# A change to a kernel

A Trainium2 kernel in Tile. Each change is traced through the code before it is run; then its result is given, and at the end why.

## The inputs

From the reference program:

~~~python
D_MODEL = 2048
BATCH = 1
SEQ = 512
DEPTH = 1
CHUNK = 64
D_CONV = 1024
CONV_WIDTH = 31
N_HEADS = 16
HEAD_DIM = 64
D_ATTN = N_HEADS * HEAD_DIM
IDX_HEADS = 16
IDX_DIM = 64
TOPK_MAX = 256
Q_BLOCK = 128
N_BRANCH = 2
D_FF = -(-8 * D_MODEL // (3 * 256)) * 256
EPS = 1e-6
SZ_GLU = 2 * D_CONV
SZ_IQ = IDX_HEADS * IDX_DIM
SZ_GATE = N_BRANCH * D_MODEL
OFF_1 = SZ_GLU
OFF_2 = OFF_1 + D_ATTN
OFF_3 = OFF_2 + D_ATTN
OFF_4 = OFF_3 + D_ATTN
OFF_5 = OFF_4 + SZ_IQ
OFF_6 = OFF_5 + IDX_DIM
OFF_7 = OFF_6 + IDX_HEADS
D_IN = OFF_7 + SZ_GATE
kernel_name = "hybrid_conformer_dsa_block"
_drawn_inputs = setup_inputs
def setup_inputs(seed: int = 0) -> dict:
    key = jax.random.key(seed)
    ks = jax.random.split(key, 20)
    f32 = jnp.float32
    def nrm(k, shape, fan_in, gain=1.0):
        return jax.random.normal(k, shape, f32) * (gain * fan_in ** -0.5)
    def ones_noise(k, shape):
        return 1.0 + 0.05 * jax.random.normal(k, shape, f32)
    L = DEPTH
    return {
        "x": jax.random.normal(ks[0], (BATCH, SEQ, D_MODEL), f32),
        "c": jax.random.normal(ks[1], (BATCH, D_MODEL), f32),
        "w_ada": nrm(ks[2], (L, D_MODEL, 6 * D_MODEL), D_MODEL, 0.5),
        "b_ada": 0.02 * jax.random.normal(ks[3], (L, 6 * D_MODEL), f32),
        "g_pre_mix": ones_noise(ks[4], (L, D_MODEL)),
        "w_in": nrm(ks[5], (L, D_MODEL, D_IN), D_MODEL),
        "w_dw": nrm(ks[6], (L, CONV_WIDTH, D_CONV), CONV_WIDTH),
        "b_dw": 0.02 * jax.random.normal(ks[7], (L, D_CONV), f32),
        "g_conv_ln": ones_noise(ks[8], (L, D_CONV)),
        "b_conv_ln": 0.02 * jax.random.normal(ks[9], (L, D_CONV), f32),
        "w_conv_out": nrm(ks[10], (L, D_CONV, D_MODEL), D_CONV),
        "w_attn_out": nrm(ks[11], (L, D_ATTN, D_MODEL), D_ATTN),
        "w_o": nrm(ks[12], (L, D_MODEL, D_MODEL), D_MODEL),
        "g_post_mix": ones_noise(ks[13], (L, D_MODEL)),
        "g_pre_ffn": ones_noise(ks[14], (L, D_MODEL)),
        "w_gate": nrm(ks[15], (L, D_MODEL, D_FF), D_MODEL),
        "w_up": nrm(ks[16], (L, D_MODEL, D_FF), D_MODEL),
        "w_down": nrm(ks[17], (L, D_FF, D_MODEL), D_FF),
        "g_post_ffn": ones_noise(ks[18], (L, D_MODEL)),
    }
def setup_inputs(seed=0):
    import zlib
    import numpy as np
    out = dict(_drawn_inputs(seed))
    spreads = {}
    factors = {'b_dw': 5.749,
     'g_conv_ln': 3.823,
     'b_conv_ln': 8.0,
     'g_post_mix': 3.674,
     'g_pre_ffn': 2.867,
     'g_post_ffn': 4.09}
    for name, (base, spread) in spreads.items():
        noise = np.random.default_rng([zlib.crc32(name.encode()), seed]).standard_normal(out[name].shape)
        drawn = base * np.exp(spread * noise) if base else spread * noise
        out[name] = __import__('jax').numpy.asarray(drawn.astype(out[name].dtype))
    for name, factor in factors.items():
        out[name] = (out[name] * factor).astype(out[name].dtype)
    return out
~~~

## The kernel

This version passes the check below.

~~~python
from contextlib import ExitStack
import concourse.bass as bass
import concourse.tile as tile
from concourse import mybir
from concourse.masks import make_identity
from concourse._compat import with_exitstack
F32 = mybir.dt.float32
F32R = mybir.dt.float32r
AF = mybir.ActivationFunctionType
ALU = mybir.AluOpType
P = 128
D = 2048
S = 512
KT = D // P
NB = S // P
DC = 1024
DA = 1024
HEADS = 16
HD = 64
CW = 31
TOPK = 128
FF = 5632
EPS = 1e-6
OFF_Q = 2048
OFF_K = 3072
OFF_V = 4096
OFF_QI = 5120
OFF_GA = 6224
OFF_GB = 8272
NEG = -3.0e38
USED = -3.4e38
AHEAD = 4000
@with_exitstack
def block_kernel(ctx: ExitStack, tc, x, c, w_ada, b_ada, g_pre_mix, w_in, w_dw, b_dw,
                 g_conv_ln, b_conv_ln, w_conv_out, w_attn_out, w_o, g_post_mix,
                 g_pre_ffn, w_gate, w_up, w_down, g_post_ffn, out):
    nc = tc.nc
    x, out = x[0], out[0]
    w_ada, w_in, w_conv_out, w_attn_out, w_o, w_gate, w_up, w_down = (
        w[0] for w in (w_ada, w_in, w_conv_out, w_attn_out, w_o, w_gate, w_up, w_down))
    def rows(w):
        return w.rearrange("(t p) n -> p t n", p=P)
    ada_r, win_r, wc_r, wa_r, wo_r, wg_r, wu_r, wd_r = (
        rows(w) for w in (w_ada, w_in, w_conv_out, w_attn_out, w_o, w_gate, w_up, w_down))
    const = ctx.enter_context(tc.tile_pool(name="const", bufs=1))
    wp = ctx.enter_context(tc.tile_pool(name="wp", bufs=3))
    big = ctx.enter_context(tc.tile_pool(name="big", bufs=1))
    wk = ctx.enter_context(tc.tile_pool(name="wk", bufs=1))
    ps = ctx.enter_context(tc.tile_pool(name="ps", bufs=1, space=bass.MemoryType.PSUM))
    dram = ctx.enter_context(tc.tile_pool(name="dram", bufs=1, space=bass.MemoryType.DRAM))
    def big_a(name, dt):
        return big.tile([P, 8192], dt, tag="A", bufs=2, name=name)
    def pair(name):
        return ps.tile([P, 2, 512], F32, tag="M", bufs=2, name=name)
    def single(name):
        return ps.tile([P, 512], F32, tag="S", bufs=4, name=name)
    def work(name, dt=F32, n=512):
        return wk.tile([P, n], dt, tag="work", bufs=5, name=name)
    def chan(name):
        return wk.tile([P, S + CW - 1], F32, tag="u", bufs=9, name=name)
    def tiny(name, n):
        return wk.tile([P, n], F32, tag="tiny", bufs=8, name=name)
    def load(parts):
        raw = wp.tile([P, 1024], F32, tag="raw", name="raw")
        used = 0
        for src, n in parts:
            dst = raw[:, used:used + n]
            if len(src.shape) == 3:
                dst = dst.rearrange("p (a b) -> p a b", a=src.shape[1])
            elif len(src.shape) == 4:
                dst = dst.rearrange("p (a b c) -> p a b c", a=src.shape[1], b=src.shape[2])
            nc.sync.dma_start(dst, src)
            used += n
        return raw, used
    def halves(hi, lo, src):
        nc.scalar.activation(hi, src, AF.Copy)
        nc.vector.tensor_sub(lo, src, hi.bitcast(F32))
    def weights(parts):
        with tc.high_priority(offset=AHEAD):
            raw, n = load(parts)
            hi = wp.tile([P, 1024], F32R, tag="hi", name="whi")
            lo = wp.tile([P, 1024], F32R, tag="lo", name="wlo")
            halves(hi[:, :n], lo[:, :n], raw[:, :n])
        return hi, lo
    def mm3(o, sh, sl, mh, ml, start, stop):
        nc.tensor.matmul(o, sh, mh, start=start, stop=False)
        nc.tensor.matmul(o, sh, ml, start=False, stop=False)
        nc.tensor.matmul(o, sl, mh, start=False, stop=stop)
    ident = const.tile([P, P], F32, name="ident")
    make_identity(nc, ident)
    ones = const.tile([P, P], F32, name="ones")
    nc.vector.memset(ones, 1.0)
    mhalf = const.tile([P, 4], F32, name="mhalf")
    nc.vector.memset(mhalf, -0.5)
    def rstd(dst, ss, n, cols):
        nc.vector.tensor_scalar(dst, ss, 1.0 / n, EPS, op0=ALU.mult, op1=ALU.add)
        nc.gpsimd.tensor_tensor(dst, dst, mhalf[:, :cols], ALU.pow)
    row_a = work("row_a", n=512)
    row_b = work("row_b", n=512)
    nc.gpsimd.dma_start(row_a[0:96, :P], b_ada[0].rearrange("(r p) -> r p", p=P))
    nc.gpsimd.dma_start(row_a[96:112, :P], c[0].rearrange("(r p) -> r p", p=P))
    nc.gpsimd.dma_start(row_a[112:128, :P], g_pre_mix[0].rearrange("(r p) -> r p", p=P))
    nc.gpsimd.dma_start(row_b[0:16, :P], g_pre_ffn[0].rearrange("(r p) -> r p", p=P))
    nc.gpsimd.dma_start(row_b[16:24, :P], g_conv_ln[0].rearrange("(r p) -> r p", p=P))
    nc.gpsimd.dma_start(row_b[24:32, :P], b_conv_ln[0].rearrange("(r p) -> r p", p=P))
    nc.gpsimd.dma_start(row_b[32:40, :P], b_dw[0].rearrange("(r p) -> r p", p=P))
    taps = w_dw[0].rearrange("t (j p) -> (t j) p", p=P)
    nc.gpsimd.dma_start(row_b[0:124, 128:256], taps[0:124])
    nc.gpsimd.dma_start(row_b[0:124, 256:384], taps[124:248])
    col_a = const.tile([P, P], F32, name="col_a")
    col_b = const.tile([P, 40], F32, name="col_b")
    wdw = const.tile([P, 248], F32, name="wdw")
    tp = single("tp_small")
    nc.tensor.transpose(tp[:, 0:128], row_a[:, :P], ident)
    nc.tensor.transpose(tp[:, 128:168], row_b[0:40, :P], ident[:40, :40])
    nc.tensor.transpose(tp[:, 168:292], row_b[0:124, 128:256], ident[:124, :124])
    nc.tensor.transpose(tp[:, 292:416], row_b[0:124, 256:384], ident[:124, :124])
    nc.vector.tensor_copy(col_a, tp[:, 0:128])
    nc.vector.tensor_copy(col_b, tp[:, 128:168])
    nc.vector.tensor_copy(wdw, tp[:, 168:416])
    g1c = col_a[:, 112:128]
    g2c = col_b[:, 0:16]
    gcc, bcc, bdc = col_b[:, 16:24], col_b[:, 24:32], col_b[:, 32:40]
    cs = const.tile([P, KT], F32, name="cs")
    nc.scalar.activation(cs, col_a[:, 96:112], AF.Silu)
    nc.vector.tensor_scalar_add(col_a[:, 16:32], col_a[:, 16:32], 1.0)
    nc.vector.tensor_scalar_add(col_a[:, 64:80], col_a[:, 64:80], 1.0)
    scale1 = const.tile([P, KT], F32, name="scale1")
    shift1 = const.tile([P, KT], F32, name="shift1")
    scale2 = const.tile([P, KT], F32, name="scale2")
    shift2 = const.tile([P, KT], F32, name="shift2")
    def ada_sum(which, c0, n, row=None):
        acc = work("ada_acc", n=512)
        per = 1024 // n
        for t0 in range(0, KT, per):
            raw, _ = load([(ada_r[:, t0:t0 + per, which * D + c0:which * D + c0 + n], 1024)])
            r3 = raw.rearrange("p (a b) -> p a b", a=per)
            for i in range(per):
                t = t0 + i
                if t == 0:
                    nc.vector.tensor_scalar_mul(acc[:, :n], r3[:, i], cs[:, 0:1])
                else:
                    nc.vector.scalar_tensor_tensor(acc[:, :n], r3[:, i], cs[:, t:t + 1],
                                                   acc[:, :n], ALU.mult, ALU.add)
        return acc
    def ada_cols(acc, n, dst):
        for j in range(n // P):
            nc.tensor.matmul(dst[:, j:j + 1], acc[:, j * P:(j + 1) * P], ones[:, 0:1],
                             start=True, stop=True)
    xnT = big.tile([P, KT, S], F32, tag="Z", name="xnT")
    xw = big.tile([P, 8192], F32, tag="T", name="xw")
    for b in range(NB):
        xb = xw[:, (b % 3) * D:(b % 3 + 1) * D]
        for q in range(2):
            nc.sync.dma_start(xb[:, q * 1024:(q + 1) * 1024],
                              x[b * P:(b + 1) * P, q * 1024:(q + 1) * 1024])
        ss = tiny("ss", 1)
        nc.scalar.activation(xw[:, 3 * D:4 * D], xb, AF.Square, accum_out=ss)
        r = tiny("r", 1)
        rstd(r, ss, D, 1)
        nc.vector.tensor_scalar_mul(xb, xb, r)
        for k0 in range(0, KT, 8):
            tpx = pair("tpx")
            for k in range(8):
                nc.tensor.transpose(tpx[:, k // 4, (k % 4) * P:(k % 4 + 1) * P],
                                    xb[:, (k0 + k) * P:(k0 + k + 1) * P], ident)
            nc.scalar.activation(
                xnT[:, k0:k0 + 8, b * P:(b + 1) * P],
                tpx.rearrange("p a (k s) -> p (a k) s", k=4), AF.Copy)
    h_hi = big_a("h_hi", F32R).rearrange("p (k s) -> p k s", k=KT)
    h_lo = big_a("h_lo", F32R).rearrange("p (k s) -> p k s", k=KT)
    st = [pair("st0"), pair("st1")]
    st = [st[0][:, 0], st[0][:, 1], st[1][:, 0], st[1][:, 1], single("st2"), single("st3"),
          single("st4")]
    for k0 in range(0, KT, 2):
        acc_s = ada_sum(1, k0 * P, 256)
        acc_b = ada_sum(0, k0 * P, 256)
        ac = single("ac")
        ada_cols(acc_s, 256, ac[:, 0:2])
        ada_cols(acc_b, 256, ac[:, 2:4])
        nc.vector.tensor_add(scale1[:, k0:k0 + 2], ac[:, 0:2], col_a[:, 16 + k0:18 + k0])
        nc.vector.tensor_mul(scale1[:, k0:k0 + 2], scale1[:, k0:k0 + 2], g1c[:, k0:k0 + 2])
        nc.vector.tensor_add(shift1[:, k0:k0 + 2], ac[:, 2:4], col_a[:, k0:k0 + 2])
        for k in (k0, k0 + 1):
            nc.scalar.activation(xnT[:, k], xnT[:, k], AF.Identity, bias=shift1[:, k:k + 1],
                                 scale=scale1[:, k:k + 1])
            halves(h_hi[:, k], h_lo[:, k], xnT[:, k])
            raw, n = load([(win_r[:, k, OFF_QI + 256:OFF_GA], OFF_GA - OFF_QI - 256)])
            whi = wp.tile([P, 1024], F32R, tag="hi", name="whi")
            wlo = wp.tile([P, 1024], F32R, tag="lo", name="wlo")
            halves(whi[:, :n], wlo[:, :n], raw[:, :n])
            for j, o in enumerate(st):
                m = min(P, n - j * P)
                mm3(o[:m], whi[:, j * P:j * P + m], wlo[:, j * P:j * P + m],
                    h_hi[:, k], h_lo[:, k], k == 0, k == KT - 1)
    idx = big.tile([P, 8192], F32, tag="T", name="idx")
    qiT = idx[:, 0:4096].rearrange("p (t s) -> p t s", t=8)
    kiT = idx[:, 4096:4608]
    wiT = idx[:, 4608:5120]
    for j in range(6):
        if j % 2:
            nc.vector.tensor_copy(qiT[:, 2 + j], st[j])
        else:
            nc.scalar.activation(qiT[:, 2 + j], st[j], AF.Copy)
    nc.scalar.activation(kiT[0:64], st[6][0:64], AF.Copy)
    nc.scalar.activation(kiT[64:128], st[6][0:64], AF.Copy)
    nc.scalar.activation(wiT[0:16], st[6][64:80], AF.Copy)
    wi = const.tile([P, NB, 16], F32, name="wi")
    wps = single("wps")
    for b in range(NB):
        nc.tensor.transpose(wps[:, b * 16:(b + 1) * 16], wiT[0:16, b * P:(b + 1) * P],
                            ident[:16, :16])
    nc.scalar.activation(wi.rearrange("p b h -> p (b h)"), wps[:, :64], AF.Copy,
                         scale=(HD ** -0.5) * (HEADS ** -0.5))
    def proj_pair(parts_of, klen, sh, sl, name):
        pm = pair(name)
        for k0 in range(0, klen, 4):
            whi, wlo = weights(parts_of(k0))
            for kk in range(4):
                k = k0 + kk
                for j in range(2):
                    lo_col = parts_of.col(kk, j)
                    mm3(pm[:, j], whi[:, lo_col:lo_col + P], wlo[:, lo_col:lo_col + P],
                        sh[:, k], sl[:, k], k == 0, k == klen - 1)
        return pm
    class Adjacent:
        def __init__(self, w, c0):
            self.w, self.c0 = w, c0
        def __call__(self, k0):
            return [(self.w[:, k0:k0 + 4, self.c0:self.c0 + 256], 1024)]
        def col(self, kk, j):
            return kk * 256 + j * P
    class Apart:
        def __init__(self, *srcs):
            self.srcs = srcs
        def __call__(self, k0):
            return [(w[:, k0:k0 + 4, c0:c0 + P], 512) for w, c0 in self.srcs]
        def col(self, kk, j):
            return j * 512 + kk * P
    pm = proj_pair(Adjacent(win_r, OFF_QI), KT, h_hi, h_lo, "qi01")
    for j in range(2):
        nc.scalar.activation(qiT[:, j], pm[:, j], AF.Copy)
    vz = big.tile([P, 8192], F32, tag="Z", name="vz")
    vv = vz[:, 0:4096].rearrange("p (b n) -> p b n", b=NB)
    qk = [vz[:, 4096 + 1024 * i:4096 + 1024 * (i + 1)].rearrange("p (a s) -> p a s", a=2)
          for i in range(2)]
    bias, pos = [], 6144
    for b in range(NB):
        bias.append(vz[:, pos:pos + (b + 1) * P])
        pos += (b + 1) * P
    nc.vector.memset(bias[0], 0.0)
    nc.vector.memset(bias[0][0:64, 64:128], NEG)
    def score_head(b, h):
        n = (b + 1) * P
        t, r0 = h // 2, (h % 2) * 64
        sp = single("score")
        nc.tensor.matmul(sp[:, :n], qiT[r0:r0 + 64, t, b * P:(b + 1) * P],
                         kiT[r0:r0 + 64, :n], start=True, stop=True)
        rel = work("rel")
        nc.scalar.activation(rel[:, :n], sp[:, :n], AF.Relu)
        if h == 0:
            nc.vector.tensor_scalar_mul(bias[b], rel[:, :n], wi[:, b, h:h + 1])
        else:
            nc.vector.scalar_tensor_tensor(bias[b], rel[:, :n], wi[:, b, h:h + 1], bias[b],
                                           ALU.mult, ALU.add)
    def pick(b):
        nc.vector.memset(bias[b][0:64, b * P + 64:(b + 1) * P], NEG)
        for _ in range(TOPK // 8):
            m8 = tiny("m8", 8)
            nc.vector.max(m8, bias[b])
            nc.vector.match_replace(bias[b], m8, bias[b], USED)
        nc.vector.tensor_scalar(bias[b], bias[b], USED, NEG, op0=ALU.not_equal, op1=ALU.mult)
    units = [(score_head, (b, h)) for b in range(1, NB) for h in range(HEADS)]
    scoring = []
    for i, u in enumerate(units):
        scoring.append(u)
        if i % HEADS == HEADS - 1:
            scoring.append((pick, (u[1][0],)))
    u_t, conv_t = [], []
    def conv(i):
        acc = chan("conv")
        u = u_t[i]
        nc.vector.tensor_scalar(acc[:, :S], u[:, 0:S], wdw[:, i:i + 1], bdc[:, i:i + 1],
                                op0=ALU.mult, op1=ALU.add)
        for t in range(1, CW):
            nc.vector.scalar_tensor_tensor(acc[:, :S], u[:, t:t + S],
                                           wdw[:, t * 8 + i:t * 8 + i + 1], acc[:, :S],
                                           ALU.mult, ALU.add)
        conv_t.append(acc[:, :S])
    done = 0
    for i in range(8):
        pm = proj_pair(Apart((win_r, i * P), (win_r, DC + i * P)), KT, h_hi, h_lo, "glu")
        sg = work("sg")
        nc.scalar.activation(sg, pm[:, 1], AF.Sigmoid)
        u = chan("u")
        nc.vector.memset(u[:, :CW - 1], 0.0)
        nc.vector.tensor_mul(u[:, CW - 1:], pm[:, 0], sg)
        u_t.append(u)
        upto = len(scoring) * (i + 1) // 8
        for f, a in scoring[done:upto]:
            f(*a)
        done = upto
        if i >= 6:
            conv(i - 6)
    for g in range(2):
        pv = pair("v_p")
        banks = [pv[:, 0], pv[:, 1], single("v_s"), single("v_s")]
        for k0 in range(0, KT, 2):
            whi, wlo = weights([(win_r[:, k0:k0 + 2, OFF_V + g * 512:OFF_V + (g + 1) * 512], 1024)])
            for kk in range(2):
                k = k0 + kk
                for b in range(NB):
                    mm3(banks[b], h_hi[:, k, b * P:(b + 1) * P], h_lo[:, k, b * P:(b + 1) * P],
                        whi[:, kk * 512:(kk + 1) * 512], wlo[:, kk * 512:(kk + 1) * 512],
                        k == 0, k == KT - 1)
        for b in range(NB):
            nc.scalar.activation(vv[:, b, g * 512:(g + 1) * 512], banks[b], AF.Copy)
        conv(2 + 2 * g)
        conv(3 + 2 * g)
    att = big.tile([P, 2, 8, S], F32R, tag="T", name="att")
    def attend(j, b, qT, kT):
        n = (b + 1) * P
        o2 = tiny("o2", P)
        for i in range(2):
            h, r0 = 2 * j + i, i * 64
            lg = single("lg")
            nc.tensor.matmul(lg[:, :n], qT[r0:r0 + 64, b * P:(b + 1) * P], kT[r0:r0 + 64, :n],
                             start=True, stop=True)
            pr = work("pr")
            nm = tiny("nm", 1)
            nc.vector.tensor_tensor_reduce(pr[:, :n], lg[:, :n], bias[b], -(HD ** -0.5), 3.4e38,
                                           ALU.add, ALU.min, nm)
            rs = tiny("rs", 1)
            nc.scalar.activation(pr[:, :n], pr[:, :n], AF.Exp, bias=nm, scale=-1.0, accum_out=rs)
            rr = tiny("rr", 1)
            nc.vector.reciprocal(rr, rs)
            pt = single("pt")
            for kb in range(b + 1):
                nc.tensor.transpose(pt[:, kb * P:(kb + 1) * P], pr[:, kb * P:(kb + 1) * P], ident)
            pT = work("pT")
            nc.scalar.activation(pT[:, :n], pt[:, :n], AF.Copy)
            po = single("po")
            for kb in range(b + 1):
                nc.tensor.matmul(po[:, :HD], pT[:, kb * P:(kb + 1) * P],
                                 vv[:, kb, h * HD:(h + 1) * HD], start=kb == 0, stop=kb == b)
            nc.vector.tensor_scalar_mul(o2[:, i * HD:(i + 1) * HD], po[:, :HD], rr)
        ot = single("ot")
        nc.tensor.transpose(ot[:, :P], o2, ident)
        halves(att[:, 0, j, b * P:(b + 1) * P], att[:, 1, j, b * P:(b + 1) * P], ot[:, :P])
    def layer_norm():
        mp = single("mp")
        for i in range(8):
            nc.tensor.matmul(mp, ones, conv_t[i], start=i == 0, stop=i == 7)
        mean = work("mean")
        nc.scalar.activation(mean, mp, AF.Copy, scale=1.0 / DC)
        for i in range(8):
            nc.vector.tensor_sub(conv_t[i], conv_t[i], mean)
        for i in range(8):
            sq = work("sq")
            nc.scalar.activation(sq, conv_t[i], AF.Square)
            vpi = single("vpi")
            for b in range(NB):
                nc.tensor.matmul(vpi[:, b:b + 1], sq[:, b * P:(b + 1) * P], ones[:, 0:1],
                                 start=True, stop=True)
            if i == 0:
                nc.vector.tensor_copy(lnv, vpi[:, :NB])
            else:
                nc.vector.tensor_add(lnv, lnv, vpi[:, :NB])
        rstd(lnv, lnv, DC, NB)
        rp = single("rp")
        for b in range(NB):
            nc.tensor.transpose(rp[:, b * P:(b + 1) * P], lnv[:, b:b + 1].to_broadcast([P, P]), ident)
        rb = work("rb")
        nc.scalar.activation(rb, rp, AF.Copy)
        for i in range(8):
            nc.vector.tensor_mul(conv_t[i], conv_t[i], rb)
            nc.scalar.activation(conv_t[i], conv_t[i], AF.Silu, bias=bcc[:, i:i + 1],
                                 scale=gcc[:, i:i + 1])
    lnv = const.tile([P, NB], F32, name="lnv")
    for j in range(8):
        pm = proj_pair(Apart((win_r, OFF_Q + j * P), (win_r, OFF_K + j * P)), KT, h_hi, h_lo, "qkp")
        t = qk[j % 2]
        nc.scalar.activation(t[:, 0], pm[:, 0], AF.Copy)
        nc.scalar.activation(t[:, 1], pm[:, 1], AF.Copy)
        for b in range(NB):
            attend(j, b, t[:, 0], t[:, 1])
        if j < 2:
            conv(6 + j)
        if j == 4:
            layer_norm()
    zz = big.tile([P, 2, 8, S], F32R, tag="Z", name="zz")
    for i in range(8):
        halves(zz[:, 0, i], zz[:, 1, i], conv_t[i])
    merged_d = dram.tile([P, KT, S], F32, name="merged_d")
    post_g = {}
    def ada_cols_unit(which, c0, dst, add, g=None):
        acc = ada_sum(which, c0, 512)
        ac = single("ac2")
        ada_cols(acc, 512, ac)
        k0 = c0 // P
        nc.vector.tensor_add(dst[:, k0:k0 + 4], ac[:, 0:4], col_a[:, which * 16 + k0:which * 16 + k0 + 4])
        if g is not None:
            nc.vector.tensor_mul(dst[:, k0:k0 + 4], dst[:, k0:k0 + 4], g[:, k0:k0 + 4])
    def ada_row_unit(which, c0, gain):
        acc = ada_sum(which, c0, 512)
        br = work("br")
        nc.sync.dma_start(br[0:1, :], b_ada[:, which * D + c0:which * D + c0 + 512])
        nc.vector.tensor_add(acc[0:1, :], acc[0:1, :], br[0:1, :])
        bp = single("bp")
        nc.tensor.matmul(bp, ones, acc, start=True, stop=True)
        gt = chan("gt")
        nc.sync.dma_start(gt[:, :512], gain[0:1, c0:c0 + 512].to_broadcast([P, 512]))
        nc.vector.tensor_mul(gt[:, :512], gt[:, :512], bp)
        post_g[which, c0 // 512] = gt[:, :512]
    side = [lambda q=q: ada_cols_unit(4, q * 512, scale2, True, g2c) for q in range(4)]
    side += [lambda q=q: ada_cols_unit(3, q * 512, shift2, True) for q in range(4)]
    side += [lambda q=q: ada_row_unit(2, q * 512, g_post_mix) for q in range(4)]
    def gates(n):
        pm = proj_pair(Apart((win_r, OFF_GA + n * P), (win_r, OFF_GB + n * P)), KT, h_hi, h_lo, "gate")
        sg = []
        for j in range(2):
            s = work("sgate")
            nc.scalar.activation(s, pm[:, j], AF.Sigmoid)
            sg.append(s)
        return sg
    for n in range(KT):
        sg = gates(n)
        pm = pair("y")
        src = Apart((wc_r, n * P), (wa_r, n * P))
        for k0 in range(0, 8, 4):
            whi, wlo = weights(src(k0))
            for kk in range(4):
                k = k0 + kk
                for j, m in enumerate((zz, att)):
                    cc = src.col(kk, j)
                    mm3(pm[:, j], whi[:, cc:cc + P], wlo[:, cc:cc + P], m[:, 0, k], m[:, 1, k],
                        k == 0, k == 7)
        for j in range(2):
            nc.vector.tensor_mul(sg[j], pm[:, j], sg[j])
        nc.vector.tensor_add(sg[0], sg[0], sg[1])
        nc.sync.dma_start(merged_d[:, n], sg[0])
        if 1 <= n <= 12:
            side[n - 1]()
    h2_hi = big.tile([P, KT, S], F32R, tag="T", name="h2_hi")
    h2_lo = big.tile([P, KT, S], F32R, tag="Z", name="h2_lo")
    x1_d = dram.tile([P, NB, D], F32, name="x1_d")
    def w_o_half(t):
        mt = big_a("mt", F32R).rearrange("p (a k s) -> p a k s", a=2, k=KT)
        for k0 in range(0, KT, 4):
            raw, n = load([(merged_d[:, k0:k0 + 4, t * 256:(t + 1) * 256], 1024)])
            r3 = raw.rearrange("p (a b) -> p a b", a=4)
            halves(mt[:, 0, k0:k0 + 4], mt[:, 1, k0:k0 + 4], r3)
        pa, pb = pair("wo_a"), pair("wo_b")
        banks = [[pa[:, 0], pa[:, 1], pb[:, 0], pb[:, 1]], [single("wo_s") for _ in range(4)]]
        for k in range(KT):
            for q in range(2):
                whi, wlo = weights([(wo_r[:, k, q * 1024:(q + 1) * 1024], 1024)])
                for i in range(2):
                    for e in range(2):
                        mm3(banks[i][2 * q + e], mt[:, 0, k, i * P:(i + 1) * P],
                            mt[:, 1, k, i * P:(i + 1) * P], whi[:, e * 512:(e + 1) * 512],
                            wlo[:, e * 512:(e + 1) * 512], k == 0, k == KT - 1)
        pt = big_a("post", F32).rearrange("p (i a n) -> p i a n", i=2, a=2)
        for i in range(2):
            b = 2 * t + i
            o, xr = pt[:, i, 0], pt[:, i, 1]
            nc.sync.dma_start(xr, x[b * P:(b + 1) * P])
            ss4, ss = tiny("ss4", 4), tiny("ssa", 1)
            for q in range(4):
                cs_ = slice(q * 512, (q + 1) * 512)
                nc.vector.tensor_copy(o[:, cs_], banks[i][q])
                jk = work("jk")
                nc.scalar.activation(jk, banks[i][q], AF.Square, accum_out=ss4[:, q:q + 1])
            nc.vector.tensor_reduce(ss, ss4, axis=mybir.AxisListType.X, op=ALU.add)
            r = tiny("r1", 1)
            rstd(r, ss, D, 1)
            ss4b, ssb = tiny("ss4b", 4), tiny("ssb", 1)
            for q in range(4):
                cs_ = slice(q * 512, (q + 1) * 512)
                nc.vector.scalar_tensor_tensor(o[:, cs_], o[:, cs_], r, post_g[2, q],
                                               ALU.mult, ALU.mult)
                nc.vector.tensor_add(o[:, cs_], o[:, cs_], xr[:, cs_])
                jk = work("jk")
                nc.scalar.activation(jk, o[:, cs_], AF.Square, accum_out=ss4b[:, q:q + 1])
            nc.sync.dma_start(x1_d[:, b], o)
            nc.vector.tensor_reduce(ssb, ss4b, axis=mybir.AxisListType.X, op=ALU.add)
            r2 = tiny("r2", 1)
            rstd(r2, ssb, D, 1)
            nc.vector.tensor_scalar_mul(xr, o, r2)
        return pt
    def h2_half(t, pt):
        for k0 in range(0, KT, 2):
            tp2 = single("tp2").rearrange("p (a s) -> p a s", a=2)
            hh = work("hh").rearrange("p (a s) -> p a s", a=2)
            for kk in range(2):
                for i in range(2):
                    nc.tensor.transpose(tp2[:, kk, i * P:(i + 1) * P],
                                        pt[:, i, 1, (k0 + kk) * P:(k0 + kk + 1) * P], ident)
            for kk in range(2):
                k = k0 + kk
                nc.vector.tensor_scalar(hh[:, kk], tp2[:, kk], scale2[:, k:k + 1],
                                        shift2[:, k:k + 1], op0=ALU.mult, op1=ALU.add)
            ts_ = slice(t * 256, (t + 1) * 256)
            halves(h2_hi[:, k0:k0 + 2, ts_], h2_lo[:, k0:k0 + 2, ts_], hh)
    def four(name):
        pm = pair(name)
        return [pm[:, 0], pm[:, 1], single(name + "_s"), single(name + "_s")]
    def gate_up(banks, g, ts_):
        for k0 in range(0, KT, 4):
            for side_, w in enumerate((wg_r, wu_r)):
                src = Adjacent(w, g * 256)
                whi, wlo = weights(src(k0))
                for kk in range(4):
                    k = k0 + kk
                    for j in range(2):
                        cc = src.col(kk, j)
                        mm3(banks[2 * side_ + j][:, ts_], whi[:, cc:cc + P], wlo[:, cc:cc + P],
                            h2_hi[:, k, ts_], h2_lo[:, k, ts_], k == 0, k == KT - 1)
    h2_half(0, w_o_half(0))
    pt1 = w_o_half(1)
    first = four("ff")
    gate_up(first, 0, slice(0, 256))
    h2_half(1, pt1)
    gate_up(first, 0, slice(256, 512))
    facc = big_a("facc", F32).rearrange("p (b n) -> p b n", b=NB)
    ssf = const.tile([P, NB, 4], F32, name="ssf")
    chunks, g0 = [], 0
    for n in (4, 4, 4, 4, 3, 3):
        chunks.append(list(range(g0, g0 + n)))
        g0 += n
    late = [lambda q=q: ada_row_unit(5, q * 512, g_post_ffn) for q in range(4)]
    x1t = None
    for ci, groups in enumerate(chunks):
        at = big_a("at", F32R).rearrange("p (a k s) -> p a k s", a=2, k=8)
        for gi, g in enumerate(groups):
            if g == 0:
                banks = first
            else:
                banks = four("ff")
                gate_up(banks, g, slice(0, S))
            for j in range(2):
                sl = work("silu")
                nc.scalar.activation(sl, banks[j], AF.Silu)
                nc.vector.tensor_mul(sl, sl, banks[2 + j])
                halves(at[:, 0, 2 * gi + j], at[:, 1, 2 * gi + j], sl)
            if 4 <= g < 16 and g % 3 == 0 and late:
                late.pop(0)()
        nk = 2 * len(groups)
        kbase = 2 * groups[0]
        last = ci == len(chunks) - 1
        if last:
            x1t = big.tile([P, NB, D], F32, tag="T", name="x1t")
            nc.sync.dma_start(x1t, x1_d)
        for q in range(4):
            cs_ = slice(q * 512, (q + 1) * 512)
            banks = four("dn")
            pieces = []
            inner = last and q == 3
            for k0 in range(0, nk, 2):
                whi, wlo = weights([(wd_r[:, kbase + k0:kbase + k0 + 2, cs_], 1024)])
                pieces += [(whi[:, :512], wlo[:, :512]), (whi[:, 512:], wlo[:, 512:])]
                if not inner:
                    for k in (k0, k0 + 1):
                        for b in range(NB):
                            mm3(banks[b], at[:, 0, k, b * P:(b + 1) * P], at[:, 1, k, b * P:(b + 1) * P],
                                *pieces[k], k == 0, k == nk - 1)
            for b in range(NB):
                if inner:
                    for k in range(nk):
                        mm3(banks[b], at[:, 0, k, b * P:(b + 1) * P], at[:, 1, k, b * P:(b + 1) * P],
                            *pieces[k], k == 0, k == nk - 1)
                if ci == 0:
                    nc.scalar.activation(facc[:, b, cs_], banks[b], AF.Copy)
                else:
                    nc.vector.tensor_add(facc[:, b, cs_], facc[:, b, cs_], banks[b])
                if last:
                    jk = work("jk")
                    nc.scalar.activation(jk, facc[:, b, cs_], AF.Square, accum_out=ssf[:, b, q:q + 1])
                if inner:
                    ss, r = tiny("ssz", 1), tiny("rz", 1)
                    nc.vector.tensor_reduce(ss, ssf[:, b], axis=mybir.AxisListType.X, op=ALU.add)
                    rstd(r, ss, D, 1)
                    for e in range(4):
                        es = slice(e * 512, (e + 1) * 512)
                        nc.vector.scalar_tensor_tensor(facc[:, b, es], facc[:, b, es], r,
                                                       post_g[5, e], ALU.mult, ALU.mult)
                        nc.vector.tensor_add(facc[:, b, es], facc[:, b, es], x1t[:, b, es])
                        nc.sync.dma_start(out[b * P:(b + 1) * P, es], facc[:, b, es])
_INS = ["x", "c", "w_ada", "b_ada", "g_pre_mix", "w_in", "w_dw", "b_dw", "g_conv_ln", "b_conv_ln",
        "w_conv_out", "w_attn_out", "w_o", "g_post_mix", "g_pre_ffn", "w_gate", "w_up", "w_down",
        "g_post_ffn"]
def kernel(**inputs):
    import numpy as _np
    import concourse.bacc as _bacc
    from concourse.bass_utils import run_bass_kernel_spmd as _run
    nc = _bacc.Bacc("TRN2", target_bir_lowering=False, num_devices=1)
    arrays, args = {}, []
    for name in _INS:
        a = _np.ascontiguousarray(inputs[name])
        arrays[f"in_{name}_dram"] = a
        args.append(nc.dram_tensor(f"in_{name}_dram", a.shape, mybir.dt.from_np(a.dtype),
                                   kind="ExternalInput").ap())
    args.append(nc.dram_tensor("out_0_dram", (1, S, D), F32, kind="ExternalOutput").ap())
    with tile.TileContext(nc) as tc:
        block_kernel(tc, *args)
    r = _run(nc, [arrays], core_ids=[0])
    return r.results[0]["out_0_dram"]
~~~

## The check

Each version is built for the chip and then run in the instruction-level simulator with its race detector on. The run must end, and the outputs must be finite and agree with the reference within bounds. A version can fail by a data race, a semaphore race, a deadlock, NaN or inf, wrong values, a read of memory that it has not written, or a refusal by the build. The simulator fills memory that was never written with NaN and refuses most reads of bytes that still belong to an earlier tile. Tile gives a tile its slot at its first write; tiles of one tag take their slots in the order in which the code first writes them, while other ready work may be reordered; a deadlock over slots is found when the kernel is built.

## Change 1, to the kernel above

~~~diff
--- before.py
+++ after.py
@@ -55,9 +55,11 @@
     def single(name):
         return ps.tile([P, 512], F32, tag="S", bufs=4, name=name)
     def work(name, dt=F32, n=512):
-        return wk.tile([P, n], dt, tag="work", bufs=5, name=name)
+        return wk.tile([P, n], dt, tag="work", bufs=6, name=name)
     def chan(name):
-        return wk.tile([P, S + CW - 1], F32, tag="u", bufs=9, name=name)
+        return wk.tile([P, S + CW - 1], F32, tag="u", bufs=10, name=name)
+    def side_raw(name):
+        return wk.tile([P, 512], F32, tag="side", bufs=2, name=name)
     def tiny(name, n):
         return wk.tile([P, n], F32, tag="tiny", bufs=8, name=name)
     def load(parts):
@@ -142,6 +144,16 @@
                 else:
                     nc.vector.scalar_tensor_tensor(acc[:, :n], r3[:, i], cs[:, t:t + 1],
                                                    acc[:, :n], ALU.mult, ALU.add)
+        return acc
+    def ada_side(which, c0):
+        acc = wk.tile([P, 512], F32, tag="acc", bufs=1, name="acc")
+        for t in range(KT):
+            raw = side_raw("ada_raw")
+            nc.sync.dma_start(raw, ada_r[:, t, which * D + c0:which * D + c0 + 512])
+            if t == 0:
+                nc.vector.tensor_scalar_mul(acc, raw, cs[:, 0:1])
+            else:
+                nc.vector.scalar_tensor_tensor(acc, raw, cs[:, t:t + 1], acc, ALU.mult, ALU.add)
         return acc
     def ada_cols(acc, n, dst):
         for j in range(n // P):
@@ -300,8 +312,8 @@
         for f, a in scoring[done:upto]:
             f(*a)
         done = upto
-        if i >= 6:
-            conv(i - 6)
+        if i in (3, 5, 7):
+            conv((i - 3) // 2)
     for g in range(2):
         pv = pair("v_p")
         banks = [pv[:, 0], pv[:, 1], single("v_s"), single("v_s")]
@@ -315,12 +327,11 @@
                         k == 0, k == KT - 1)
         for b in range(NB):
             nc.scalar.activation(vv[:, b, g * 512:(g + 1) * 512], banks[b], AF.Copy)
-        conv(2 + 2 * g)
-        conv(3 + 2 * g)
+        conv(3 + g)
     att = big.tile([P, 2, 8, S], F32R, tag="T", name="att")
     def attend(j, b, qT, kT):
         n = (b + 1) * P
-        o2 = tiny("o2", P)
+        o2 = wk.tile([P, P], F32, tag="o2", bufs=2, name="o2")
         for i in range(2):
             h, r0 = 2 * j + i, i * 64
             lg = single("lg")
@@ -382,49 +393,54 @@
         t = qk[j % 2]
         nc.scalar.activation(t[:, 0], pm[:, 0], AF.Copy)
         nc.scalar.activation(t[:, 1], pm[:, 1], AF.Copy)
-        for b in range(NB):
+        for b in reversed(range(NB)):
             attend(j, b, t[:, 0], t[:, 1])
-        if j < 2:
-            conv(6 + j)
-        if j == 4:
+        if j in (0, 2, 4):
+            conv(5 + j // 2)
+        if j == 6:
             layer_norm()
-    zz = big.tile([P, 2, 8, S], F32R, tag="Z", name="zz")
-    for i in range(8):
-        halves(zz[:, 0, i], zz[:, 1, i], conv_t[i])
     merged_d = dram.tile([P, KT, S], F32, name="merged_d")
     post_g = {}
-    def ada_cols_unit(which, c0, dst, add, g=None):
-        acc = ada_sum(which, c0, 512)
+    def ada_cols_unit(which, c0, dst, g=None):
+        acc = ada_side(which, c0)
+        yield
         ac = single("ac2")
         ada_cols(acc, 512, ac)
         k0 = c0 // P
         nc.vector.tensor_add(dst[:, k0:k0 + 4], ac[:, 0:4], col_a[:, which * 16 + k0:which * 16 + k0 + 4])
         if g is not None:
             nc.vector.tensor_mul(dst[:, k0:k0 + 4], dst[:, k0:k0 + 4], g[:, k0:k0 + 4])
+        yield
     def ada_row_unit(which, c0, gain):
-        acc = ada_sum(which, c0, 512)
-        br = work("br")
+        acc = ada_side(which, c0)
+        br = side_raw("br")
         nc.sync.dma_start(br[0:1, :], b_ada[:, which * D + c0:which * D + c0 + 512])
         nc.vector.tensor_add(acc[0:1, :], acc[0:1, :], br[0:1, :])
+        gt = chan("gt")
+        nc.sync.dma_start(gt[:, :512], gain[0:1, c0:c0 + 512].to_broadcast([P, 512]))
+        yield
         bp = single("bp")
         nc.tensor.matmul(bp, ones, acc, start=True, stop=True)
-        gt = chan("gt")
-        nc.sync.dma_start(gt[:, :512], gain[0:1, c0:c0 + 512].to_broadcast([P, 512]))
         nc.vector.tensor_mul(gt[:, :512], gt[:, :512], bp)
         post_g[which, c0 // 512] = gt[:, :512]
-    side = [lambda q=q: ada_cols_unit(4, q * 512, scale2, True, g2c) for q in range(4)]
-    side += [lambda q=q: ada_cols_unit(3, q * 512, shift2, True) for q in range(4)]
-    side += [lambda q=q: ada_row_unit(2, q * 512, g_post_mix) for q in range(4)]
+        yield
+    side = [ada_cols_unit(4, q * 512, scale2, g2c) for q in range(4)]
+    side += [ada_cols_unit(3, q * 512, shift2) for q in range(4)]
+    side += [ada_row_unit(2, q * 512, g_post_mix) for q in range(4)]
     def gates(n):
         pm = proj_pair(Apart((win_r, OFF_GA + n * P), (win_r, OFF_GB + n * P)), KT, h_hi, h_lo, "gate")
         sg = []
         for j in range(2):
-            s = work("sgate")
-            nc.scalar.activation(s, pm[:, j], AF.Sigmoid)
-            sg.append(s)
+            g = chan("sgate")[:, :S] if n == 0 else work("sgate")
+            nc.scalar.activation(g, pm[:, j], AF.Sigmoid)
+            sg.append(g)
         return sg
+    waiting = [gates(0), gates(1)]
+    zz = big.tile([P, 2, 8, S], F32R, tag="Z", name="zz")
+    for i in range(8):
+        halves(zz[:, 0, i], zz[:, 1, i], conv_t[i])
     for n in range(KT):
-        sg = gates(n)
+        sg = waiting.pop(0)
         pm = pair("y")
         src = Apart((wc_r, n * P), (wa_r, n * P))
         for k0 in range(0, 8, 4):
@@ -439,55 +455,62 @@
             nc.vector.tensor_mul(sg[j], pm[:, j], sg[j])
         nc.vector.tensor_add(sg[0], sg[0], sg[1])
         nc.sync.dma_start(merged_d[:, n], sg[0])
-        if 1 <= n <= 12:
-            side[n - 1]()
+        if 1 <= n < 13:
+            next(side[n - 1])
+        if n < 12:
+            next(side[n])
+        if n + 2 < KT:
+            waiting.append(gates(n + 2))
     h2_hi = big.tile([P, KT, S], F32R, tag="T", name="h2_hi")
     h2_lo = big.tile([P, KT, S], F32R, tag="Z", name="h2_lo")
     x1_d = dram.tile([P, NB, D], F32, name="x1_d")
     def w_o_half(t):
         mt = big_a("mt", F32R).rearrange("p (a k s) -> p a k s", a=2, k=KT)
-        for k0 in range(0, KT, 4):
-            raw, n = load([(merged_d[:, k0:k0 + 4, t * 256:(t + 1) * 256], 1024)])
-            r3 = raw.rearrange("p (a b) -> p a b", a=4)
-            halves(mt[:, 0, k0:k0 + 4], mt[:, 1, k0:k0 + 4], r3)
+        for k0 in range(0, KT, 2):
+            r3 = chan("mraw")[:, :512].rearrange("p (a b) -> p a b", a=2)
+            nc.sync.dma_start(r3, merged_d[:, k0:k0 + 2, t * 256:(t + 1) * 256])
+            halves(mt[:, 0, k0:k0 + 2], mt[:, 1, k0:k0 + 2], r3)
         pa, pb = pair("wo_a"), pair("wo_b")
         banks = [[pa[:, 0], pa[:, 1], pb[:, 0], pb[:, 1]], [single("wo_s") for _ in range(4)]]
         for k in range(KT):
-            for q in range(2):
-                whi, wlo = weights([(wo_r[:, k, q * 1024:(q + 1) * 1024], 1024)])
-                for i in range(2):
+            ws = [weights([(wo_r[:, k, q * 1024:(q + 1) * 1024], 1024)]) for q in range(2)]
+            for i in range(2):
+                for q in range(2):
+                    whi, wlo = ws[q]
                     for e in range(2):
                         mm3(banks[i][2 * q + e], mt[:, 0, k, i * P:(i + 1) * P],
                             mt[:, 1, k, i * P:(i + 1) * P], whi[:, e * 512:(e + 1) * 512],
                             wlo[:, e * 512:(e + 1) * 512], k == 0, k == KT - 1)
         pt = big_a("post", F32).rearrange("p (i a n) -> p i a n", i=2, a=2)
+        ss4 = [tiny("ss4", 4) for _ in range(2)]
+        for i in range(2):
+            nc.sync.dma_start(pt[:, i, 1], x[(2 * t + i) * P:(2 * t + i + 1) * P])
+        for i in range(2):
+            for q in range(4):
+                nc.vector.tensor_copy(pt[:, i, 0, q * 512:(q + 1) * 512], banks[i][q])
+                jk = work("jk")
+                nc.scalar.activation(jk, banks[i][q], AF.Square, accum_out=ss4[i][:, q:q + 1])
+        return pt, ss4
+    def post_half(t, pt, ss4):
         for i in range(2):
             b = 2 * t + i
             o, xr = pt[:, i, 0], pt[:, i, 1]
-            nc.sync.dma_start(xr, x[b * P:(b + 1) * P])
-            ss4, ss = tiny("ss4", 4), tiny("ssa", 1)
-            for q in range(4):
-                cs_ = slice(q * 512, (q + 1) * 512)
-                nc.vector.tensor_copy(o[:, cs_], banks[i][q])
-                jk = work("jk")
-                nc.scalar.activation(jk, banks[i][q], AF.Square, accum_out=ss4[:, q:q + 1])
-            nc.vector.tensor_reduce(ss, ss4, axis=mybir.AxisListType.X, op=ALU.add)
             r = tiny("r1", 1)
-            rstd(r, ss, D, 1)
-            ss4b, ssb = tiny("ss4b", 4), tiny("ssb", 1)
+            nc.vector.tensor_reduce(r, ss4[i], axis=mybir.AxisListType.X, op=ALU.add)
+            rstd(r, r, D, 1)
+            ssb = tiny("ssb", 4)
             for q in range(4):
                 cs_ = slice(q * 512, (q + 1) * 512)
                 nc.vector.scalar_tensor_tensor(o[:, cs_], o[:, cs_], r, post_g[2, q],
                                                ALU.mult, ALU.mult)
                 nc.vector.tensor_add(o[:, cs_], o[:, cs_], xr[:, cs_])
                 jk = work("jk")
-                nc.scalar.activation(jk, o[:, cs_], AF.Square, accum_out=ss4b[:, q:q + 1])
+                nc.scalar.activation(jk, o[:, cs_], AF.Square, accum_out=ssb[:, q:q + 1])
             nc.sync.dma_start(x1_d[:, b], o)
-            nc.vector.tensor_reduce(ssb, ss4b, axis=mybir.AxisListType.X, op=ALU.add)
             r2 = tiny("r2", 1)
-            rstd(r2, ssb, D, 1)
+            nc.vector.tensor_reduce(r2, ssb, axis=mybir.AxisListType.X, op=ALU.add)
+            rstd(r2, r2, D, 1)
             nc.vector.tensor_scalar_mul(xr, o, r2)
-        return pt
     def h2_half(t, pt):
         for k0 in range(0, KT, 2):
             tp2 = single("tp2").rearrange("p (a s) -> p a s", a=2)
@@ -516,8 +539,11 @@
                         cc = src.col(kk, j)
                         mm3(banks[2 * side_ + j][:, ts_], whi[:, cc:cc + P], wlo[:, cc:cc + P],
                             h2_hi[:, k, ts_], h2_lo[:, k, ts_], k == 0, k == KT - 1)
-    h2_half(0, w_o_half(0))
-    pt1 = w_o_half(1)
+    pt0, ssq0 = w_o_half(0)
+    post_half(0, pt0, ssq0)
+    pt1, ssq1 = w_o_half(1)
+    h2_half(0, pt0)
+    post_half(1, pt1, ssq1)
     first = four("ff")
     gate_up(first, 0, slice(0, 256))
     h2_half(1, pt1)
@@ -528,7 +554,7 @@
     for n in (4, 4, 4, 4, 3, 3):
         chunks.append(list(range(g0, g0 + n)))
         g0 += n
-    late = [lambda q=q: ada_row_unit(5, q * 512, g_post_ffn) for q in range(4)]
+    late = [ada_row_unit(5, q * 512, g_post_ffn) for q in range(4)]
     x1t = None
     for ci, groups in enumerate(chunks):
         at = big_a("at", F32R).rearrange("p (a k s) -> p a k s", a=2, k=8)
@@ -543,8 +569,8 @@
                 nc.scalar.activation(sl, banks[j], AF.Silu)
                 nc.vector.tensor_mul(sl, sl, banks[2 + j])
                 halves(at[:, 0, 2 * gi + j], at[:, 1, 2 * gi + j], sl)
-            if 4 <= g < 16 and g % 3 == 0 and late:
-                late.pop(0)()
+            if 4 <= g < 12:
+                next(late[(g - 4) // 2])
         nk = 2 * len(groups)
         kbase = 2 * groups[0]
         last = ci == len(chunks) - 1
~~~

### Trace

1. Hunks in order.
- `work` bufs 5→6, `chan` (tag u) 9→10, new tag `side` ([P,512], 2 bufs).
- `ada_side`: new tag `acc` (1 buf), 16 DMAs of [P,512] per call.
- Convs move: 0,1,2 at glu i=3,5,7; 3,4 after the v groups; 5,6,7 after j=0,2,4. `layer_norm` moves to j=6.
- `o2` leaves tag tiny for its own tag (2 bufs). `attend` runs b=3..0.
- Side units become two-stage generators. Gates run two trips ahead, and gate 0 lives in tag u. `zz` is written after gates 0 and 1.
- `w_o_half` stages merged_d through tag u, nests i outside q, and is split from `post_half`. `h2_half(0)` follows `w_o_half(1)`.
- `late` is driven by `next` for g=4..11.

2. Does SBUF hold the growth? In bytes per partition, padded to 32:
- wp: 3 tags × 3 × 4096 = 36864.
- big: A 65536, Z 32768, T 32768 = 131072.
- wk: work 6×2048 = 12288; u, 542×4 = 2168 padded to 2176, ×10 = 21760; side 4096; acc 2048; o2 2×512 = 1024. Tiny's widest tile is now `m8`, 32 bytes, ×8 = 256. Sum 41472.
- const: 512 ident, 512 ones, 32 mhalf, 512 col_a, 160 col_b, 992 wdw, 64 cs, 256 for scales and shifts, 256 wi, 32 lnv, 64 ssf = 3392.
- Total 212800. The Trainium skill's SBUF page gives 224 KiB minus 16 KiB of descriptor scratch, about 208 KiB = 212992. It fits, with little to spare. Any constant that the builder itself reserves is not printed, so a margin this thin remains an open risk rather than a shown failure. PSUM stays 2×2 + 4 = 8 banks.

3. Can tag u run out? First-write order: u0 u1 u2 u3 c0 u4 u5 c1 u6 u7 c2 c3 c4 c5 c6 c7. Each conv frees its u. Live counts: 4, 5→4, 6, 7→6, 8, 9→8, then 9→8 for each later conv. The peak is 9 of 10. After c7, eight convs are live, and gate 0 takes two more through `chan("sgate")[:, :S]`, making exactly 10. Nothing else asks for u until `gt` at side unit 8, by which time the `zz` halves have read all `conv_t` and trip n=0 has stored sg[0]. Four `gt` for which=2 then stay, leaving six slots for the 16 `mraw` tiles, each freed by its `halves`. The four late `gt` come after `post_half(1)`, the last reader of `post_g[2, q]`. No cycle.

4. Is every conv made once, in index order? 0,1,2 from `(i - 3) // 2`; 3,4 from `3 + g`; 5,6,7 from `5 + j // 2`. `conv(0)` at i=3 reads u_t[0], and `conv(2)` at i=7 reads u_t[2]; both exist. `conv_t` is indexed 0..7 in append order, and all eight stand before `layer_norm` at j=6. Channel order matches `gcc[:, i:i + 1]`.

5. Does tag work hold the gates? Gate 1 holds two. At the end of n=0, gate 2 takes two: four. At n=1 the first pair is consumed into sg[0] and sent by DMA, then gate 3 takes two: at most six even while that DMA is in flight. The side units no longer take from work, so nothing sits between them. At n=13, `n + 2 < KT` admits gate 15; at n=14 and 15 nothing is added. Sixteen pops, sixteen gates.

6. Could the Z turn-over block? `zz` needs `vz` free; its last readers are `attend(7, ...)` through `vv`, `qk` and `bias`, all issued before. Gates 0 and 1 read only h_hi, h_lo and weights, so they wait on nothing from `zz`. Their pair tiles are released by the sigmoids, not by the later product.

7. Generators: n=0 starts side[0]. n=1 finishes side[0], then starts side[1]. n=11 finishes 10 and starts 11; n=12 finishes 11. The single `acc` slot is read by `ada_cols` or the `bp` matmul before the next `tensor_scalar_mul(acc, ...)`, so one buffer suffices. In `ada_side`, t=0 writes all 512 columns of `acc` before any accumulate, and `raw` is fully loaded each time. `br` writes row 0 and only row 0 is read. `gt` columns 0..511 are loaded before the multiply. Late: g=4,5 drive unit 0, g=10,11 drive unit 3, two `next` each; no StopIteration, and `post_g[5, e]` is complete before the last chunk.

8. Tag A across the reordered halves: mt0, pt0, mt1, pt1 in first-write order. mt0 and pt0 replace h_hi and h_lo, whose last reader is gate 15. mt1 takes mt0's slot after the first half's matmuls. While mt1 and pt0 are held, what lets pt1 in, given that `h2_half(0)` now comes later? The matmuls over mt1 precede pt1's first write and release mt1; they need only banks that the first half's copies freed. So pt1 does not need pt0's release. The tp2 singles in `h2_half(0)` wait for the wo_s banks, which the copies into pt1 free. Nothing in that chain points back.

9. The i/q exchange in `w_o_half`: `ws` holds two hi/lo pairs of three slots. Each bank `banks[i][2 * q + e]` still receives one group, start at k=0 and stop at k=15, in its own bank, so no zero region is shared. `mt[:, 0, k0:k0 + 2]` and r3 are both [P,2,256]; eight trips cover 16 k.

10. `post_half`: `tensor_reduce(r, ss4[i])`, then `rstd(r, r, D, 1)` in place, legal as with lnv. The ss4 columns are all written by the four Squares; ssb likewise. Tiny demand is two ss4 plus r1, ssb and r2, below 8. `xr` is loaded by DMA in `w_o_half` before the add, and overwritten with the scaled row that `h2_half` transposes. The values are unchanged.

11. `attend` reversed: every bias is picked during the glu trips, so b=3 first reads finished bytes. Two o2 buffers are each freed by the transpose into ot; both halves are written before it.

12. Weighing: no fault followed to a failure. The riskiest new accesses are the full tag u (10 of 10, relieved by the `zz` halves reading `conv_t`) and pt1's slot (relieved by mt1's last matmul). The thin space margin is the leading residual doubt, pointing at a build refusal. The forecast is that the version passes.

Verdict before the run: it passes the check (chance of passing: 80 in 100).

### Result

The version passed the check.

## Why change 1 passed

A near version deadlocked:

~~~text
DeadlockException: Deadlock detected!
Tile acc_13974 (needed by I-13977, InstTensorScalarPtr from kernel.py::154) is waiting for a slot of tag 'acc' (without tag= or offset=, a tile's tag is its name) of pool 'wk' (bufs=1); all of that tag's slots are held by acc_13411.
Tile ada_raw_13981 (needed by I-13982, InstDMACopy from kernel.py::152) is waiting for a slot of tag 'side' of pool 'wk' (bufs=2); all of that tag's slots are held by ada_raw_13975, ada_raw_13978.
Tile tp2_10871 (needed by I-10873, InstMatmult from kernel.py::520) is waiting for a slot of tag 'S' of pool 'ps' (bufs=4); all of that tag's slots are held by wo_s_10567, wo_s_10568, wo_s_10569, wo_s_10570.
[cut]
~~~

From that version to this one (the hunks that bear on the fault; one other is left out):

~~~diff
--- before.py
+++ after.py
@@ -465,5 +465,5 @@
     h2_lo = big.tile([P, KT, S], F32R, tag="Z", name="h2_lo")
     x1_d = dram.tile([P, NB, D], F32, name="x1_d")
-    def w_o_half(t, midway=None):
+    def w_o_half(t):
         mt = big_a("mt", F32R).rearrange("p (a k s) -> p a k s", a=2, k=KT)
         for k0 in range(0, KT, 2):
@@ -475,6 +475,4 @@
         for k in range(KT):
             ws = [weights([(wo_r[:, k, q * 1024:(q + 1) * 1024], 1024)]) for q in range(2)]
-            if k == 8 and midway:
-                midway()
             for i in range(2):
                 for q in range(2):
@@ -485,18 +483,21 @@
                             wlo[:, e * 512:(e + 1) * 512], k == 0, k == KT - 1)
         pt = big_a("post", F32).rearrange("p (i a n) -> p i a n", i=2, a=2)
+        ss4 = [tiny("ss4", 4) for _ in range(2)]
+        for i in range(2):
+            nc.sync.dma_start(pt[:, i, 1], x[(2 * t + i) * P:(2 * t + i + 1) * P])
+        for i in range(2):
+            for q in range(4):
+                nc.vector.tensor_copy(pt[:, i, 0, q * 512:(q + 1) * 512], banks[i][q])
+                jk = work("jk")
+                nc.scalar.activation(jk, banks[i][q], AF.Square, accum_out=ss4[i][:, q:q + 1])
+        return pt, ss4
+    def post_half(t, pt, ss4):
         for i in range(2):
             b = 2 * t + i
             o, xr = pt[:, i, 0], pt[:, i, 1]
-            nc.sync.dma_start(xr, x[b * P:(b + 1) * P])
-            ss4, ss = tiny("ss4", 4), tiny("ssa", 1)
-            for q in range(4):
-                cs_ = slice(q * 512, (q + 1) * 512)
-                nc.vector.tensor_copy(o[:, cs_], banks[i][q])
-                jk = work("jk")
-                nc.scalar.activation(jk, banks[i][q], AF.Square, accum_out=ss4[:, q:q + 1])
-            nc.vector.tensor_reduce(ss, ss4, axis=mybir.AxisListType.X, op=ALU.add)
             r = tiny("r1", 1)
-            rstd(r, ss, D, 1)
-            ss4b, ssb = tiny("ss4b", 4), tiny("ssb", 1)
+            nc.vector.tensor_reduce(r, ss4[i], axis=mybir.AxisListType.X, op=ALU.add)
+            rstd(r, r, D, 1)
+            ssb = tiny("ssb", 4)
             for q in range(4):
                 cs_ = slice(q * 512, (q + 1) * 512)
@@ -540,6 +540,9 @@
                         mm3(banks[2 * side_ + j][:, ts_], whi[:, cc:cc + P], wlo[:, cc:cc + P],
                             h2_hi[:, k, ts_], h2_lo[:, k, ts_], k == 0, k == KT - 1)
-    pt0 = w_o_half(0)
-    pt1 = w_o_half(1, lambda: h2_half(0, pt0))
+    pt0, ssq0 = w_o_half(0)
+    post_half(0, pt0, ssq0)
+    pt1, ssq1 = w_o_half(1)
+    h2_half(0, pt0)
+    post_half(1, pt1, ssq1)
     first = four("ff")
     gate_up(first, 0, slice(0, 256))
~~~

The place most likely to break was `h2_half(0, ...)` against the second output half. `w_o_half(1)` holds all four tag-S slots as `wo_s` banks from k=0 until its copies and Squares have read them; each `tp2` needs one of those slots.

The near version ran `midway()` at `k == 8`, so `h2_half(0, pt0)` fell inside those open accumulations. Its message names exactly this: `tp2_10871` waits for tag S, held by `wo_s_10567` to `wo_s_10570`.

The message is cut, so the closing edge is likely this one: `hh` and `jk` share tag work, and tiles of one tag are first written in code order. The `jk` of half 1 came behind `hh`; `hh` needs `tp2`; `tp2` needs banks that the Square into `jk` must read first. The `acc` and `ada_raw` lines have higher ids and belong to later work, likely stalled behind it.

The passing version writes `pt1, ssq1 = w_o_half(1)` and only then `h2_half(0, pt0)`. All eight copies and Squares of half 1, with their `jk`, precede the first `hh` and `tp2`, so the banks come free without either. The deciding rule, slots in first-write order, is Tile's; the code gives that order.

On a chip. No chip run of this version is shown, and a pass in the simulator leaves that open.

The trace in hindsight. Step 8 decided it: it followed what pt1 and the `tp2` singles wait for. Its chain is incomplete. False there: the wo_s banks, "which the copies into pt1 free"; the Square into `jk` also reads `banks[i][q]`, so a bank frees after both. That second reader, through tag work, is likely what closed the near version's cycle, and the step never checks it. The same step's banks "that the first half's copies freed" leave out the same Square. Step 11's "every bias is picked during the glu trips" is false for `bias[0]`, which two memsets fill before those trips and `pick` never touches; its bytes are finished all the same. The other counts hold on recount: 212800 bytes, tag u peaking at 9 and then exactly 10, six work tiles at most during the gates, sixteen gates. The pass settles the space doubt of step 2, including any unprinted builder constants, and the full tag u of step 3.

To carry over. When work that takes PSUM slots moves near an accumulation holding every slot of that tag, list every reader that must finish before a bank frees, and check that no reader's output tile shares a tag with, and comes in code order behind, a tile that waits on those banks.
